# A change to a kernel

A Trainium2 kernel in raw Bass. Each change is traced through the code before it is run; then its result is given, and at the end why.

## The inputs

From the reference program:

~~~python
D_MODEL = 1024
BATCH = 1
SEQ = 512
DEPTH = 1
MIX_WIDTH = D_MODEL
GLA_HEADS = 4
GLA_DV = MIX_WIDTH // 2 // GLA_HEADS
GLA_DK = GLA_DV // 2
GLA_GATE_RANK = 16
GLA_GATE_NORM = 16.0
GLA_CHUNK = 64
SWA_HEAD_DIM = 64
SWA_Q_HEADS = MIX_WIDTH // 2 // SWA_HEAD_DIM
SWA_KV_HEADS = 2
SWA_BLOCK = 128
SWA_WINDOW = 128
REL_BUCKETS = 32
REL_MAX_DIST = 128
D_FF = 4 * D_MODEL
NORM_EPS = 1e-6
COL_SIZES = (
    GLA_HEADS * GLA_DK,
    GLA_HEADS * GLA_DK,
    GLA_HEADS * GLA_DV,
    GLA_HEADS * GLA_DV,
    2 * GLA_GATE_RANK,
    SWA_Q_HEADS * SWA_HEAD_DIM,
    SWA_KV_HEADS * SWA_HEAD_DIM,
    SWA_KV_HEADS * SWA_HEAD_DIM,
)
IN_COLS = int(sum(COL_SIZES))
SPLITS = [int(s) for s in np.cumsum(COL_SIZES)[:-1]]
DEPTH_2 = 2
HEAD_DIM = 64
Q_HEADS = 8
KV_HEADS = 2
GROUP = Q_HEADS // KV_HEADS
ATTN_WIDTH = Q_HEADS * HEAD_DIM
KV_WIDTH = KV_HEADS * HEAD_DIM
WINDOW = 128
BLOCK = 128
POOL_WIDTH = D_MODEL - ATTN_WIDTH
POOL_WINDOWS = (2, 4, 8, 16)
CONV_K = 31
def setup_inputs(seed=0):
    out = dict(first_inputs(seed))
    for name, value in second_inputs(seed + 1).items():
        if name != "x":
            out[name + "_2"] = value
    return out
def setup_inputs(seed=0):
    import zlib
    import numpy as np
    out = dict(_drawn_inputs(seed))
    spreads = {}
    factors = {'gla_norm': 2.888,
     'swa_sink': 64.0,
     'norm_mix_post': 2.937,
     'norm_mlp_pre': 10.244,
     'norm_mlp_post': 13.203,
     'a_sinks_2': 24.874,
     'c_dw_b_2': 15.511,
     'c_ln_b_2': 48.02,
     'pre_norm_2': 2.671,
     'post_norm_2': 11.351,
     'b_pool_scale_2': 3.141,
     'c_ln_g_2': 18.327}
    for name, (base, spread) in spreads.items():
        noise = np.random.default_rng([zlib.crc32(name.encode()), seed]).standard_normal(out[name].shape)
        drawn = base * np.exp(spread * noise) if base else spread * noise
        out[name] = __import__('jax').numpy.asarray(drawn.astype(out[name].dtype))
    for name, factor in factors.items():
        out[name] = (out[name] * factor).astype(out[name].dtype)
    return out
~~~

## The kernel

This version passes the check below. Parts that the changes do not touch are left out, as marked.

~~~python
import numpy as np
import concourse.bass as bass
from concourse import mybir
from contextlib import ExitStack
F32 = mybir.dt.float32
F32R = mybir.dt.float32r
I32 = mybir.dt.int32
ALU = mybir.AluOpType
ACT = mybir.ActivationFunctionType
AX = mybir.AxisListType
P = 128
TOK = 512
NBLK = TOK // P
D = 1024
KT = D // P
CW = 256
FF = 4096
HID = FF // P // 2
EPS = 1e-6
QA, KA, VA, GA, ZA, QS, KS, WIN_COLS = 0, 256, 512, 1024, 1536, 1568, 2080, 2336
AQ, AKV, AGA, AU, AGB, AIN_COLS = 0, 512, 768, 1280, 1792, 2304
GATE_RANK = 16
GLA_C = 64
NCH = TOK // GLA_C
STEPS = NBLK * 4
GATE_NORM = 16.0
QSCALE = 0.125
BAND1 = 3 * P
REPEAT = 16
BAND2 = 2 * P
LGW = BAND1 + 1
POOLW = (2, 4, 8, 16)
BOUNDARY_FILL = 10
PAIRED = 4
UPAD = 16
TAPS = 31
CPAD = TAPS - 1
DVE_TAPS = 18
ACT_TAPS = TAPS - DVE_TAPS
ADDS = ACT_TAPS - 1
TURN_TILES, TURN_CHUNKS = 4, 6
GATE_AT = (2, 5)
TURN_WORK = (((0, 0), (9, 1)), ((3, 2), (12, 3)), ((12, 4),), ((9, 5),))
TURN_AB = {0: 0, 1: 1, 3: 2, 4: 3}
V_PRE1, V_POST1, V_PREM, V_POSTM, V_PRE2A, V_POST2A, V_PRE2B, V_POST2B = [8 * i for i in range(8)]
V_DWB, V_LNG, V_LNB = 64, 72, 80
V_PSC, V_GN, V_BF, V_BB, V_N = 88, 92, 93, 95, 97
C_WIN, C_WOUT, C_UP0, C_DN0, C_UP1, C_DN1 = 0, 10, 14, 22, 30, 38
C_AIN, C_ABOUT, C_CAB, C_COUT, C_END = 46, 55, 59, 71, 75
E_WOUT, E_UP0, E_DN0, E_UP1, E_DN1 = 19, 27, 43, 51, 67
E_AIN, E_ABOUT, E_CAB, E_COUT = 75, 93, 101, 125
SLACK = {}
def t5_bucket_onehot():
    rel = np.arange(-255, 256)
    nb, max_exact = 16, 8
    n = np.abs(rel)
    large = max_exact + (np.log(np.maximum(n, 1).astype(np.float32) / max_exact)
                         / np.log(128 / max_exact) * (nb - max_exact)).astype(np.int32)
    bucket = (rel > 0) * nb + np.where(n < max_exact, n, np.minimum(large, nb - 1))
    hot = np.zeros((33, 512), np.float32)
    seen = n <= 128
    hot[bucket[seen], np.arange(511)[seen]] = 1.0
    hot[32, :511] = ~seen
    return hot
def shape_constants():
    i = np.arange(P)
    same = (i[:, None] // GLA_C) == (i[None, :] // GLA_C)
    fwd = same & (i[:, None] <= i[None, :])
    bwd = same & (i[:, None] >= i[None, :])
    restart = np.broadcast_to((np.arange(TOK) % GLA_C != 0), (P, TOK))
    t = np.arange(16)
    cnt = np.concatenate([w / np.minimum(t + 1, w) for w in POOLW])
    return np.concatenate([np.eye(P), np.ones((P, P)), fwd, bwd, restart,
                           np.broadcast_to(cnt, (P, 64))], axis=1).astype(np.float32)
def alibi_band():
    slopes = np.exp2(-8.0 * np.arange(1, 9, dtype=np.float32) / 8).astype(np.float32)
    dist = (np.arange(P)[:, None] + P - np.arange(BAND2)[None, :]).astype(np.float32)
    bias = -slopes[None, :, None] * dist[:, None, :]
    return np.where(((dist >= 0) & (dist < 128))[:, None, :], bias, np.float32(-1e30)).astype(np.float32)
def vector_rows(given):
    parts = [given["norm_mix_pre"][0], given["norm_mix_post"][0], given["norm_mlp_pre"][0], given["norm_mlp_post"][0],
             given["pre_norm_2"][0], given["post_norm_2"][0], given["pre_norm_2"][1], given["post_norm_2"][1],
             given["c_dw_b_2"][0], given["c_ln_g_2"][0], given["c_ln_b_2"][0], given["b_pool_scale_2"][0],
             given["gla_norm"][0], given["b_gate_fwd"][0], given["b_gate_bwd"][0]]
    return np.concatenate(parts).reshape(V_N, P)
MIX1_LOADS, MIX2_LOADS = 5, 4
class Chain:
    def __init__(self, eng, sem):
        self.eng, self.sem, self.n, self.reg, self.per = eng, sem, 0, None, 0
    def link(self, ins):
        self.n += 1
        ins.then_inc(self.sem, 1)
        self.eng.wait_ge(self.sem, self.n if self.reg is None else self.reg * self.per + self.n)
    def enter(self, reg, per):
        self.reg, self.per, self.start = reg, per, self.n
    def leave(self, trips):
        assert self.n - self.start == self.per, (self.n - self.start, self.per)
        self.n, self.reg = self.start + trips * self.per, None
def block_kernel(nc, a, out):
    ctx = ExitStack()
    with ctx:
        top = [(nc.sbuf_base + 31) // 32 * 32]
        def at(name, shape, offset, dt=F32):
            return nc.alloc_sbuf_tensor_at(name, shape, dt, offset=offset)
        def sb(name, shape, dt=F32):
            size = 4 * int(np.prod(shape[1:]))
            t = at(name, shape, top[0], dt)
            top[0] += (size + 31) // 32 * 32
            return t
        def sem(name):
            return ctx.enter_context(nc.semaphore(name))
# ... lines 112 to 117 left out
        R = sb("R", [P, TOK])
# ... lines 119 to 121 left out
        ident, ones = ident_ones[:, 0:P], ident_ones[:, P:2 * P]
# ... lines 123 to 125 left out
        def arena_alloc(start):
            at_ = [start]
            def take(name, shape, dt=F32):
                t = at(name, shape, at_[0], dt)
                at_[0] += (4 * int(np.prod(shape[1:])) + 31) // 32 * 32
                SLACK[name] = nc.sbuf_usable_end - at_[0]
                return t
            take.pos = at_
            return take
# ... lines 135 to 164 left out
        S = gA("S", [P, 2, 2, NCH, P])
# ... lines 166 to 173 left out
        hid_hi = mA("hid_hi", [P, HID, TOK], F32R)
# ... lines 175 to 212 left out
        tap_rows = at("tap_rows", [TAPS, D], cA.pos[0])
        o_tok = at("o_tok", [P, 2 * NBLK, 512], arena + 4 * KT * TOK)
        acc = ctx.enter_context(nc.psum_tensor("acc", [P, 4, 512], F32))
        psT = ctx.enter_context(nc.psum_tensor("psT", [P, 2, 512], F32))
        ps6 = ctx.enter_context(nc.psum_tensor("ps6", [P, 512], F32))
        ps7 = ctx.enter_context(nc.psum_tensor("ps7", [P, 512], F32))
        psTf = psT[:, :, :].rearrange("p a b -> p (a b)")
        relF_dram = nc.dram_tensor("relF_dram", [8, REPEAT, 512], F32, kind="Internal").ap()
# ... lines 221 to 223 left out
        tile_done = [sem("tile_done0"), sem("tile_done1")]
        evac_done = sem("evac_done")
# ... lines 226 to 229 left out
        taps_ps = sem("taps_ps")
# ... lines 231 to 243 left out
        sq_done = sem("sq_done")
# ... lines 245 to 257 left out
        logits_done = sem("logits_done")
        negmax_done = sem("negmax_done")
        exp_done = sem("exp_done")
        rden_done = sem("rden_done")
        pT_done = sem("pT_done")
        pTs_done = sem("pTs_done")
        pv_done = sem("pv_done")
# ... lines 265 to 269 left out
        gate_ps = sem("gate_ps")
        gx_done = sem("gx_done")
        ln_done = sem("ln_done")
        ls_done = sem("ls_done")
        bb_done = sem("bb_done")
        eb_done = sem("eb_done")
        enb_done = sem("enb_done")
# ... lines 277 to 294 left out
        on_done = sem("on_done")
        silu_done = sem("silu_done")
        og_gated = sem("og_gated")
        zt_done = sem("zt_done")
        zq_done = sem("zq_done")
        hhi_done = sem("hhi_done")
        hlo_done = sem("hlo_done")
        mix2_in = sem("mix2_in")
        upad_set = sem("upad_set")
        pooled_done = sem("pooled_done")
        wsum_done = sem("wsum_done")
        yb_ps = sem("yb_ps")
        o2_done = sem("o2_done")
        ob_done = sem("ob_done")
        silu2_done = sem("silu2_done")
        taps_in = sem("taps_in")
        sig_done = sem("sig_done")
        glu_done = sem("glu_done")
        tapw_done = sem("tapw_done")
        prod_done = sem("prod_done")
        pacc_step = sem("pacc_step")
        pacc_done = sem("pacc_done")
        vacc_step = sem("vacc_step")
        conv_step = sem("conv_step")
        musum_done = sem("musum_done")
# ... lines 320 to 329 left out
        def qdec(d, t):
            return (qdec_f, qa)[d][:, t, :]
        def kint(d, t):
            return (kint_f, ka)[d][:, t, :]
        def kst(d, t):
            return o1[:, 2 * t + d, :].rearrange("p (b n) -> p b n", b=NBLK)
        def attention_unit(k, work):
            steps = [("qk", k)] if k < STEPS else []
            steps += [("transpose", k - 1)] if 1 <= k <= STEPS else []
            steps += [("softmax", k)] if k < STEPS else []
            steps += [("turn", (k - 2) // 4)] if k >= 5 and k % 4 == 1 else []
            return steps + work + ([("pv", k - 1)] if 1 <= k <= STEPS else [])
        def half_tiles(c):
            return [("tile", c, j, h) for j in range(2) for h in range(2)]
        def first_steps(c):
            return [("pair", c), ("evacuate", c, 0), ("evacuate", c, 1), ("split", c + 2),
                    ("evacuate", c + 1, 0), ("evacuate", c + 1, 1), ("split", c + 3),
                    ("tile", c + 2, 0), ("tile", c + 2, 1)]
        def mixer1_steps():
# ... lines 349 to 351 left out
            for c in (4, 5, 6, 7, 8):
                for m, half in enumerate(half_tiles(c)[:2 if c == 8 else 4]):
# ... lines 354 to 357 left out
                        work.insert(0, ("split_lo", c + 1))
                    if c in (6, 7) and m % 2:
                        work.append(("gla_values", 2 * (c - 6) + m // 2))
                    if k >= 7 and k % 3 == 1:
                        work.insert(0, ("gla_keys", (k - 7) // 3))
                    if 3 <= k <= 16:
                        if k <= 14:
                            work.append((("gla_gate", "gla_decay", "gla_scaled")[(k - 3) % 3], (k - 3) // 3))
                    steps += attention_unit(k, work)
                    k += 1
            rest = half_tiles(8)[2:] + half_tiles(9)
# ... lines 369 to 394 left out
        def window(layer, n):
            kbs = [b for b in (range(n - 1, n + 2) if layer == 0 else range(n - 1, n + 1)) if 0 <= b < NBLK]
            return kbs, (kbs[0] - (n - 1)) * P
        LG, PT, SM, SINK, BIAS = (lg1, lg2), (pT1, pT2), (sm1, sm2), (sink1, sink2), (bias1, bias2)
        OQ = (oq1, oq2)
        QH, KH, KX, VT, VTOK, OO = (qs1, q2), (k1, k2), (k1x, k2x), (v1, v2), (v1_tok, v2_tok), (o1, o2)
        def o_tile(layer, hp):
            return (4 if layer == 0 else 0) + hp
        STEPS_OF = (mixer1_steps(), mixer2_steps())
        def before(layer, at, what):
            return sum(step[0] == what for step in STEPS_OF[layer][:at])
        def mixer_tile(c, j):
            if c < C_WOUT:
                e = 2 * c + j if c < 3 else (6 if c == 3 else 2 * c - 1 + j)
                return e, 2 + j if c == 1 else (0 if c == 3 else j)
            return E_AIN + 2 * (c - C_AIN) + j, 2 + j if c == C_AIN + 1 else j
        @block.sync
        def _(sp):
            def wait_slot(c):
                if isinstance(c, int) and c < 2:
                    return
                sp.wait_ge(lo_done, c - 1)
            def load(slot, w, n0, rows0=0, width=CW):
                rows = w[rows0:rows0 + D, :].rearrange("(k p) n -> p k n", p=P)
                for kk in (slice(0, KT // 2), slice(KT // 2, KT)):
                    sp.dma_start(raw[:, slot, kk, 0:width], rows[:, kk, bass.ds(n0, width)])\
                      .then_inc(raw_ready[slot], 16)
            def load_plain(w, c0, n, n0=0):
                with sp.Fori(0, n // 2) as i:
                    for s in range(2):
                        wait_slot(i * 2 + (c0 + s))
                        load((c0 + s) % 2, w, i * (2 * CW) + (n0 + s * CW))
# ... lines 427 to 465 left out
        def _(pe):
            def mm3(dst, hi, lo, x_hi, x_lo, first, last):
                pe.matmul(dst, hi, x_hi, start=first, stop=False)
                pe.matmul(dst, hi, x_lo, start=False, stop=False)
                return pe.matmul(dst, lo, x_hi, start=False, stop=last)
            def w_tiles(slot, k, j):
                return w_hi[:, slot, k, j * P:(j + 1) * P], w_lo[:, slot, k, j * P:(j + 1) * P]
            def keep_clock(n):
                for m in range(n):
                    pe.matmul(psT[:, 1, 0:2 * P], ones[:, :], ident_ones[:, :], start=m == 0, stop=m == n - 1)
            def project_pair(c, e, n, order=range(KT), between={}):
                if e:
                    pe.wait_ge(evac_done, e)
                order = list(order)
                def part(i, k, s):
                    if i == 0:
                        pe.wait_ge(lo_done, c + s + 1)
                    if s == 0 or i >= PAIRED:
                        pe.wait_ge(act_lo_done, 8 * n + i + 1)
                    for j in range(2):
                        last = mm3(acc[:, 2 * s + j, :], *w_tiles((c + s) % 2, k, j),
                                   act_hi[:, k, :], act_lo[:, k, :], i == 0, i == KT - 1)
                        if i == KT - 1:
                            last.then_inc(tile_done[j], 1)
                for i in range(PAIRED):
                    if i in between:
                        between[i]()
                    for s in range(2):
                        part(i, order[i], s)
                for s in range(2):
                    if PAIRED + s in between:
                        between[PAIRED + s]()
                    for i in range(PAIRED, KT):
                        part(i, order[i], s)
            def project_chunks(c, e, order=range(KT)):
                for s in range(2):
                    pe.wait_ge(lo_done, c + (s + 1))
                    for j in range(2):
                        pe.wait_ge(evac_done, e + (2 * s + j - 3))
                        for i, k in enumerate(order):
                            last = mm3(acc[:, 2 * s + j, :], *w_tiles((c_par + s) % 2, k, j),
                                       act_hi[:, k, :], act_lo[:, k, :], i == 0, i == KT - 1)
                        last.then_inc(tile_done[j], 1)
# ... lines 509 to 525 left out
            def token_sums(n):
                pe.wait_ge(sqsum_done, 7 * (n + 1))
                pe.matmul(ps7[:, :], ones[:, :], sq_sum[:, :], start=True, stop=False)
                pe.wait_ge(sq_done, 8 * (n + 1))
                pe.matmul(ps7[:, :], ones[:, :], sq[:, 1, :], start=False, stop=True).then_inc(rsum_done, 1)
# ... lines 531 to 555 left out
            def gla_sum(h):
                pe.wait_ge(ogsq_done, h + 1)
                if h >= 2:
                    pe.wait_ge(rr_done, h - 1)
                elif h == 0:
                    pe.wait_ge(kst_done, 4)
                else:
                    pe.wait_ge(o_done, 4)
                pe.matmul((ps6, ps7)[h % 2][:, :], ones[:, :], sq[:, h % 2, :], start=True, stop=True)\
                  .then_inc(ogsum_done, 1)
            def ps6_free(layer, at):
                pvs, keys = 16 * layer + before(layer, at, "pv"), before(layer, at, "gla_keys")
                if pvs:
                    pe.wait_ge(oq_done, pvs)
                if keys:
                    pe.wait_ge(kst_done, keys)
            def ps7_free(layer, at):
                turns, values = 4 * layer + before(layer, at, "turn"), before(layer, at, "gla_values")
                gates = before(layer, at, "gla_gate")
                pe.wait_ge(vtok_done, layer + 1)
                if turns:
                    pe.wait_ge(o_done, turns)
                if values:
                    pe.wait_ge(vatok_done, values)
                if gates:
                    pe.wait_ge(gx_done, gates)
# ... lines 582 to 734 left out
            for half in range(2):
# ... lines 736 to 742 left out
                with pe.Fori(0, 2) as i:
                    for pair in range(2):
                        for kg in range(2):
                            pe.wait_ge(hlo_done, HID * half + 8 * (kg + 1))
                            pe.wait_ge(lo_done, i * 4 + (c0 + 2 * pair + kg + 1))
                            for j in range(2):
                                bank = 2 * pair + j
                                if kg == 0:
                                    pe.wait_ge(evac_done, i * 4 + (e0 + bank - 3))
                                for k in range(KT):
                                    last = mm3(acc[:, bank, :], *w_tiles(kg, k, j), hid_hi[:, 8 * kg + k, :],
                                               hid_lo[:, 8 * kg + k, :], kg == 0 and k == 0, kg == 1 and k == KT - 1)
                                last.then_inc(tile_done[j], 1)
            token_sums(3)
            keep_clock(BOUNDARY_FILL)
# ... lines 758 to 762 left out
            token_sums(5)
            keep_clock(BOUNDARY_FILL)
            c_par = C_CAB
            pe.wait_ge(taps_in, 16)
            for k in range(KT):
                last = pe.transpose(ps6[:, k * TAPS:(k + 1) * TAPS], tap_rows[:, k * P:(k + 1) * P],
                                    ident[0:TAPS, 0:TAPS])
            last.then_inc(taps_ps, 1)
            project_pair(C_CAB, E_CAB, 5, between={PAIRED: lambda: token_sums(6)})
            with pe.Fori(0, TURN_CHUNKS - 1) as i:
                project_chunks(i * 2 + (C_CAB + 2), i * 4 + (E_CAB + 4))
            for k in range(KT):
# ... lines 775 to 780 left out
            for k in range(KT):
                pe.wait_ge(sq_done, 8 * 7 + k + 1)
                pe.matmul(ps7[:, :], ones[:, :], sq[:, k % 2, :], start=k == 0, stop=k == KT - 1)\
                  .then_inc(sqsum_done if k < KT - 1 else rsum_done, 1)
# ... lines 785 to 799 left out
        def _(pool):
# ... lines 801 to 806 left out
            def sum_squares(n):
                for k in range(KT - 1):
                    pool.wait_ge(sq_done, 8 * n + k + 1)
                    if k == 0:
                        if n >= 1:
                            pool.wait_ge(rsum_done, n)
                        pool.tensor_copy(sq_sum[:, :], sq[:, k % 2, :]).then_inc(sqsum_done, 1)
                    else:
                        pool.wait_ge(sqsum_done, 7 * n + k)
                        pool.tensor_tensor(sq_sum[:, :], sq_sum[:, :], sq[:, k % 2, :], ALU.add)\
                            .then_inc(sqsum_done, 1)
            def split(c):
                pool.wait_ge(hi_done, c + 1)
                pool.wait_ge(lo_done, c)
                pool.tensor_tensor(w_lo[:, c % 2, :, :], raw[:, c % 2, :, :], w_hi[:, c % 2, :, :].bitcast(F32),
                                   ALU.subtract).then_inc(lo_done, 1)
# ... lines 823 to 875 left out
                def gated(t):
                    pool.wait_ge(sig_done, i * TURN_TILES + (t + 1))
                    pool.wait_ge(conv_step, i * TURN_TILES + (max(t - 1, 0) + 1))
                    pool.tensor_tensor(glu[:, t % 2, CPAD:], ab[:, 0, :], ab[:, 1, :], ALU.mult).then_inc(glu_done, 1)
# ... lines 880 to 902 left out
        def _(act):
            chain = Chain(act, act_step)
            def exp_ln_tables():
                nc.scalar.preload_act_table_set("natural_log_exp_and_others")
# ... lines 907 to 911 left out
            def split(c):
                slot = (c if isinstance(c, int) else c_par) % 2
                if isinstance(c, int):
                    act.wait_ge(raw_ready[slot], 32 * (c // 2 + 1))
                    if c >= 2:
                        act.wait_ge(tile_done[1], c - 1)
                else:
                    act.wait_ge(raw_ready[slot], c * 16 + 16 * (2 - slot))
                    act.wait_ge(tile_done[1], c - 1)
                if isinstance(c, int) and c == 3:
                    act.activation(w_hi[:, slot, :, 0:P], raw[:, slot, :, 0:P], ACT.Copy).then_inc(hi_done, 1)
                else:
                    act.activation(w_hi[:, slot, :, :], raw[:, slot, :, :], ACT.Copy).then_inc(hi_done, 1)
            def square(n, k, src):
                if k >= 2 or (k == 0 and n >= 1):
                    act.wait_ge(sqsum_done, 7 * n + max(k - 1, 0))
                elif n >= 1:
                    act.wait_ge(rsum_done, n)
                act.activation(sq[:, k % 2, :], src, ACT.Square).then_inc(sq_done, 1)
            def token_scale(n, src=None):
                act.wait_ge(rsum_done, n + 1)
                chain.link(act.activation(R[:, :], ps7[:, :], ACT.Ln, bias=eps[:, 0:1], scale=1.0 / D))
                act.activation(R[:, :], R[:, :], ACT.Exp, scale=-0.5).then_inc(r_done, 1)
            def boundary(n, gain):
                for k in range(KT):
                    act.wait_ge(resid_done, 8 * n + k + 1 if n else KT)
                    if n == 0 and k == 0:
                        split(1)
                    act.activation(act_hi[:, k, :], resid[:, k, :], ACT.Copy, scale=vec[:, gain + k:gain + k + 1])\
                       .then_inc(act_hi_done, 1)
                    square((0, 2, 4, 6)[n], k, resid[:, k, :])
            def halves(tensor, order, wait):
                for k in order:
                    wait(act, k)
                    act.activation(act_hi[:, k, :], tensor[:, k, :], ACT.Copy).then_inc(act_hi_done, 1)
            def mixer_step_act(layer, step):
# ... lines 948 to 951 left out
                elif what == "keys_values":
                    act.wait_ge(evac_done, 6 if layer == 0 else E_AIN + 6)
                    act.activation(KX[layer][64:128, :], KH[layer][0:64, :], ACT.Copy).then_inc(kx_done, 1)
                    act.activation(KX[layer][0:64, :], KH[layer][64:128, :], ACT.Copy).then_inc(kx_done, 1)
# ... lines 956 to 1028 left out
            def head_scale(h):
                rr = (bb, eb)[h % 2]
                act.wait_ge(ogsum_done, h + 1)
                if h >= 2:
                    act.wait_ge(on_done, h - 1)
                chain.link(act.activation(rr[:, :], (ps6, ps7)[h % 2][:, :], ACT.Ln, bias=eps[:, 0:1], scale=1.0 / P))
                act.activation(rr[:, :], rr[:, :], ACT.Exp, scale=-0.5).then_inc(rr_done, 1)
# ... lines 1036 to 1040 left out
            act.wait_ge(relf_ps, 1)
            act.activation(relF[:, :], ps6[0:8, :], ACT.Copy).then_inc(relf_sb, 1)
            act.wait_ge(relf_sb, 1)
            act.dma_start(relF_dram, relF[:, :].rearrange("h (r n) -> h r n", r=1).to_broadcast([8, REPEAT, TOK]))\
               .then_inc(relf_out, 16)
            act.wait_ge(relf_out, 16)
            for group in range(P // REPEAT):
                act.dma_start(bias1[group * REPEAT:(group + 1) * REPEAT, :, :],
                              bass.AP(relF_dram.tensor, P - 1 - group * REPEAT,
                                      [[TOK - 1, REPEAT], [REPEAT * TOK, 8], [1, BAND1]])).then_inc(bias1_in, 16)
            act.dma_start(sink1[:, :], bass.AP(a["swa_sink"].tensor, 0, [[0, P], [1, 8]])).then_inc(mix1_in, 16)
            act.dma_start(masks[:, :, :], a["shapes"][:, 2 * P:4 * P].rearrange("p (d n) -> p d n", d=2))\
               .then_inc(mix1_in, 16)
# ... lines 1054 to 1063 left out
            exp_ln_tables()
            halves(o1, (0, 1, 2, 3), lambda e, k: e.wait_ge(og_gated, k + 1))
            c_par = 0
            def plain_turns(c0, turns, last=True):
                nonlocal c_par
                c_par = c0 + 1
                with act.Fori(0, turns) as i:
                    for s in range(2):
                        c_par = c0 + s + 1
                        split(i * 2 + (c0 + s + 1))
            def squares_of_y(n, e, k0=0):
                for k in range(KT):
                    act.wait_ge(evac_done, e + k + 1)
                    square(n, k, y[:, k, :])
            def out_squares(n, c, e):
                for k in range(KT):
                    if k in (0, 2, 4) and c + 2 + k // 2 < C_END:
                        split(c + 2 + k // 2)
                    act.wait_ge(evac_done, e + k + 1)
                    square(n, k, y[:, k, :])
                if c + 5 < C_END:
                    split(c + 5)
            out_squares(1, C_WOUT, E_WOUT)
# ... lines 1087 to 1089 left out
            for half in range(2):
                cu, cd = (C_UP0, C_DN0) if half == 0 else (C_UP1, C_DN1)
                peeled = half == 0
                m0 = HID * half
                e_off = (E_UP0 if half == 0 else E_UP1 - HID)
                def up_tile(h_slot, idx, hid_ap, static_idx):
                    act.wait_ge(evac_done, idx + (e_off + 1))
                    if static_idx is None or static_idx >= 2:
                        act.wait_ge(hlo_done, idx - 1)
                    act.activation(zq[:, h_slot, :], zt[:, h_slot, :], ACT.Square).then_inc(zq_done, 1)
                    act.wait_ge(zq_done, idx + 1)
                    act.wait_ge(eps_set, 1)
                    act.activation(hid_ap, zq[:, h_slot, :], ACT.Copy).then_inc(hhi_done, 1)
                first = 0
                if half == 0:
                    for s in range(2):
                        if s == 0:
                            split(cu + 2)
                        for j in range(2):
                            up_tile(j, 2 * s + j, hid_hi[:, 2 * s + j, :], 2 * s + j)
                    first = 1
                else:
                    c_par = cu
                with act.Fori(0, 4 - first) as i:
                    for s in range(2):
                        c_par = cu + s + 1
                        split(i * 2 + (cu + 2 * first + s + 1))
                        for j in range(2):
                            up_tile(j, i * 4 + (m0 + 4 * first + 2 * s + j),
                                    hid_hi[:, bass.ds(i * 4 + (4 * first + 2 * s + j), 1), :], None)
                if half == 0:
                    plain_turns(cd, 4)
                else:
                    for p in range(4):
                        split(cd + 2 * p + 1)
                        split(cd + 2 * p + 2)
                        for j in range(2):
                            act.wait_ge(evac_done, E_DN1 + 2 * p + j + 1)
                            square(3, 2 * p + j, y[:, 2 * p + j, :])
                    split(C_AIN + 1)
            token_scale(3)
            act.dma_start(sink2[:, :], bass.AP(a["a_sinks_2"].tensor, 0, [[0, P], [1, 8]])).then_inc(mix2_in, 16)
            act.dma_start(bias2[:, :, :], a["alibi"]).then_inc(mix2_in, 16)
            act.dma_start(pw[:, :, :], a["b_pool_w_2"][0].rearrange("g c d -> c g d")).then_inc(mix2_in, 16)
            act.dma_start(wcnt[:, :, :], a["shapes"][:, 4 * P + TOK:4 * P + TOK + 64]
                          .rearrange("p (g n) -> p g n", g=4)).then_inc(mix2_in, 16)
            boundary(2, V_PRE2A)
            token_scale(4)
            for step in STEPS_OF[1]:
                mixer_step_act(1, step)
            out_squares(5, C_ABOUT, E_ABOUT)
            token_scale(5)
            act.dma_start(tap_rows[:, :], a["c_dw_w_2"][0, :, 0, :]).then_inc(taps_in, 16)
            act.wait_ge(taps_ps, 1)
            act.activation(taps[:, :, :], ps6[:, 0:KT * TAPS].rearrange("p (k t) -> p k t", k=KT), ACT.Copy)\
               .then_inc(taps_done, 1)
            boundary(3, V_PRE2B)
            token_scale(6)
            with act.Fori(0, 2) as i:
                for t in range(TURN_TILES):
                    work = [(x * ACT_TAPS // DVE_TAPS, s) for x, s in TURN_WORK[t]]
                    for m in range(ACT_TAPS):
                        for x, s in work:
                            if m == (x + 3 if x else 0) and s in TURN_AB:
                                act.wait_ge(evac_done, i * (2 * TURN_CHUNKS) + (E_CAB + 2 * s + 2))
                                act.activation(ab[:, 1, :], ab[:, 1, :], ACT.Sigmoid).then_inc(sig_done, 1)
                            if m == (x + 1 if x else 0):
# ... lines 1157 to 1164 left out
                        act.activation(prod[:, (g + 4) % 4, :], glu[:, t % 2, DVE_TAPS + m:DVE_TAPS + m + TOK],
                                       ACT.Copy, scale=tapw[:, t, DVE_TAPS + m:DVE_TAPS + m + 1])\
                           .then_inc(prod_done, 1)
            act.wait_ge(evac_done, E_COUT)
            act.activation(gate[:, :, :], gate[:, :, :], ACT.Silu).then_inc(gsilu_done, 1)
            exp_ln_tables()
            act.wait_ge(musum_done, 1)
            act.activation(mu[:, :], ps6[:, :], ACT.Copy, scale=1.0 / D).then_inc(mu_done, 1)
            for k in range(KT):
                act.wait_ge(cen_done, k + 1)
# ... lines 1175 to 1192 left out
        def _(dve):
            chain = Chain(dve, dve_step)
            c_par = 0
            def split(c):
                slot = (c if isinstance(c, int) else c_par) % 2
                cols = slice(0, P) if isinstance(c, int) and c == 3 else slice(0, CW)
                dve.wait_ge(hi_done, c + 1)
                dve.tensor_tensor(w_lo[:, slot, :, cols], raw[:, slot, :, cols],
                                  w_hi[:, slot, :, cols].bitcast(F32), ALU.subtract).then_inc(lo_done, 1)
            def evac_scaled(c, j, bank, dst, rows=P):
                dve.wait_ge(tile_done[j], c + 1)
                dve.tensor_tensor(dst, acc[0:rows, bank, :], R[0:rows, :], ALU.mult).then_inc(evac_done, 1)
            def lo_of_scaled(n, k, gain):
                dve.wait_ge(act_hi_done, 8 * (0, 2, 3, 5)[n] + k + 1)
                dve.scalar_tensor_tensor(out=act_lo[:, k, :], in0=resid[:, k, :],
                                         scalar=vec[:, gain + k:gain + k + 1],
                                         in1=act_hi[:, k, :].bitcast(F32), op0=ALU.mult, op1=ALU.subtract)\
                   .then_inc(act_lo_done, 1)
            def boundary(n, post, gain, tmp):
                for k in range(KT):
                    if k == 0:
                        dve.wait_ge(r_done, 2 * n)
                    slot = k % 2 if n < 4 else k % 4
                    if n == 4 and k % 2:
                        dve.wait_ge(ty_done, k // 2 + 1)
                    else:
                        chain.link(dve.tensor_tensor(tmp[:, slot, :], y[:, k, :], R[:, :], ALU.mult))
                    dve.scalar_tensor_tensor(out=resid[:, k, :], in0=tmp[:, slot, :],
                                             scalar=vec[:, post + k:post + k + 1], in1=resid[:, k, :],
                                             op0=ALU.mult, op1=ALU.add).then_inc(resid_done, 1)
                    if gain is not None and k >= 1:
                        lo_of_scaled(n, k - 1, gain)
                if gain is not None:
                    lo_of_scaled(n, KT - 1, gain)
            def lower_halves(tensor, order, n, first):
                for m, k in enumerate(order):
                    dve.wait_ge(act_hi_done, 8 * n + first + m + 1)
                    dve.tensor_tensor(act_lo[:, k, :], tensor[:, k, :], act_hi[:, k, :].bitcast(F32), ALU.subtract)\
                       .then_inc(act_lo_done, 1)
# ... lines 1232 to 1268 left out
            def mixer_step_dve(layer, step):
# ... lines 1270 to 1360 left out
                elif what == "gla_A":
                    for d in range(2):
# ... lines 1363 to 1368 left out
                        dve.copy_predicated(Am[:, i % 2, d, :].rearrange("p (m c) -> p m c", c=P), mask,
                                            acc[:, 2 + d, :].rearrange("p (m c) -> p m c", c=P)).then_inc(Am_done, 1)
                elif what == "gla_sum" and i >= 1:
                    gla_normed(i - 1)
# ... lines 1373 to 1400 left out
            def gla_normed(h):
                dve.wait_ge(rr_done, h + 1)
                dve.tensor_tensor(o1[:, h, :], o1[:, h, :], (bb, eb)[h % 2][:, :], ALU.mult).then_inc(on_done, 1)
            def out_tiles(c, e):
                for k in range(KT):
                    if k in (0, 2, 4) and c + 2 + k // 2 < C_END:
                        split(c + 2 + k // 2)
                    dve.wait_ge(tile_done[k % 2], c + k // 2 + 1)
                    dve.tensor_copy(y[:, k, :], acc[:, k % 4, :]).then_inc(evac_done, 1)
            split(0)
            for m in range(2 * NBLK):
                b, g = m // 2, m % 2
                dve.wait_ge(xT_done, m + 1)
                dve.tensor_copy(resid[:, 4 * g:4 * g + 4, b * P:(b + 1) * P],
                                acc[:, m % 4, :].rearrange("p (k n) -> p k n", k=4)).then_inc(resid_done, 1)
            dve.wait_ge(vec_done, 1)
            dve.wait_ge(resid_done, KT)
# ... lines 1418 to 1430 left out
                if h >= 1:
                    lower_halves(o1, (h - 1,), 1, 4 + h - 1)
            lower_halves(o1, (3,), 1, 7)
            out_tiles(C_WOUT, E_WOUT)
            boundary(1, V_POST1, V_PREM, ty)
            dve.wait_ge(r_done, 3)
            def up_tile(j, bank, c, e, m, hid_ap, ring_free):
                dve.wait_ge(tile_done[j], c + 1)
                if ring_free is not None:
                    dve.wait_ge(zq_done, ring_free)
                dve.scalar_tensor_tensor(out=zt[:, j, :], in0=acc[:, bank, :], scalar=0.0, in1=R[:, :],
                                         op0=ALU.max, op1=ALU.mult).then_inc(evac_done, 1)
            for half in range(2):
                cu, cd = (C_UP0, C_DN0) if half == 0 else (C_UP1, C_DN1)
                eu, ed = (E_UP0, E_DN0) if half == 0 else (E_UP1, E_DN1)
                first = 1 if half == 0 else 0
                if half == 0:
                    split(cu + 2)
                    for m in range(4):
                        up_tile(m % 2, m, cu + m // 2, eu + m, m, None, m - 1 if m >= 2 else None)
                        dve.wait_ge(hhi_done, m + 1)
                        dve.tensor_tensor(hid_lo[:, m, :], zq[:, m % 2, :], hid_hi[:, m, :].bitcast(F32), ALU.subtract)\
                           .then_inc(hlo_done, 1)
                with dve.Fori(0, 4 - first) as i:
                    for s in range(2):
                        c_par = cu + s + 1
                        split(i * 2 + (cu + 2 * first + s + 1))
                        for j in range(2):
                            m = i * 4 + (HID * half + 4 * first + 2 * s + j)
                            mh = i * 4 + (4 * first + 2 * s + j)
                            up_tile(j, 2 * s + j, i * 2 + (cu + 2 * first + s), None, m, None, m - 1)
                            dve.wait_ge(hhi_done, m + 1)
                            dve.tensor_tensor(hid_lo[:, bass.ds(mh, 1), :], zq[:, j:j + 1, :],
                                              hid_hi[:, bass.ds(mh, 1), :].bitcast(F32), ALU.subtract)\
                               .then_inc(hlo_done, 1)
                with dve.Fori(0, 2) as i:
                    for pair in range(2):
# ... lines 1468 to 1470 left out
                        for j in range(2):
                            t = i * 4 + (2 * pair + j)
                            dve.wait_ge(tile_done[j], i * 4 + (cd + 2 * pair + 2))
                            yt = y[:, bass.ds(t, 1), :]
                            bank = acc[:, 2 * pair + j:2 * pair + j + 1, :]
                            if half == 0:
                                dve.tensor_scalar(yt, bank, 1.0, None, ALU.mult).then_inc(evac_done, 1)
                            else:
                                dve.tensor_tensor(yt, bank, yt, ALU.add).then_inc(evac_done, 1)
            boundary(2, V_POSTM, V_PRE2A, ty_e)
            for step in STEPS_OF[1]:
                mixer_step_dve(1, step)
            out_tiles(C_ABOUT, E_ABOUT)
            boundary(3, V_POST2A, V_PRE2B, ty_c)
            dve.wait_ge(r_done, 7)
            dve.wait_ge(taps_done, 1)
            dve.memset(vacc[:, 0, 0:1], 0.0).then_inc(conv_step, 1)
            dve.memset(vacc[:, 1, 0:1], 0.0).then_inc(prod_done, 1)
            with dve.Fori(0, 2) as i:
                def chunk_out(s):
                    c = C_CAB + s
                    for j in range(2):
                        dve.wait_ge(tile_done[j], i * TURN_CHUNKS + (c + 1))
                        bank = acc[:, (2 * s + j) % 4:(2 * s + j) % 4 + 1, :]
                        R3 = R[:, :].rearrange("p (a n) -> p a n", a=1)
# ... lines 1496 to 1499 left out
                        else:
                            dst = gate[:, bass.ds(i * 4 + (2 * GATE_AT.index(s) + j), 1), :]
                        dve.tensor_tensor(dst, bank, R3, ALU.mult).then_inc(evac_done, 1)
                dve.wait_ge(prod_done, i * (TURN_TILES * ACT_TAPS) + 1)
                dve.tensor_copy(tapw[:, :, 0:TAPS], taps[:, bass.ds(i * TURN_TILES, TURN_TILES), :])\
# ... lines 1505 to 1557 left out
                    dve.wait_ge(act_hi_done, 8 * 6 + m + 1)
                    dve.tensor_tensor(act_lo[:, m, :], yc[:, m % 2, :], act_hi[:, m, :].bitcast(F32), ALU.subtract)\
                       .then_inc(act_lo_done, 1)
            out_tiles(C_COUT, E_COUT)
            dve.wait_ge(r_done, 9)
            boundary(4, V_POST2B, None, ty_c)
            for f in range(1, 2 * NBLK, 2):
                dve.wait_ge(fT_done, f + 1)
                dve.tensor_copy(o_tok[:, f, :], acc[:, f % 4, :]).then_inc(fo_done[1], 1)
_INS = ["x", "norm_mix_pre", "w_in", "w_gate_up_fwd", "b_gate_fwd", "w_gate_up_bwd", "b_gate_bwd", "gla_norm",
        "swa_sink", "rel_bias", "w_out", "norm_mix_post", "norm_mlp_pre", "w_up", "w_down", "norm_mlp_post",
        "pre_norm_2", "post_norm_2", "a_w_in_2", "a_sinks_2", "b_pool_w_2", "b_pool_scale_2", "ab_w_out_2",
        "c_w_in_2", "c_dw_w_2", "c_dw_b_2", "c_ln_g_2", "c_ln_b_2", "c_w_out_2"]
def kernel(**inputs):
# ... lines 1572 to 1580 left out
    for name, v in given.items():
        arrays[f"in_{name}_dram"] = v
        args[name] = nc.dram_tensor(f"in_{name}_dram", v.shape, _mybir.dt.from_np(v.dtype), kind="ExternalInput").ap()
    out = nc.dram_tensor("out_0_dram", (1, TOK, D), F32, kind="ExternalOutput").ap()
# ... lines 1585 to 1588 left out
~~~

## The check

Each version is built for the chip and then run in the instruction-level simulator with its race detector on. The run must end, and the outputs must be finite and agree with the reference within bounds. A version can fail by a data race, a semaphore race, a deadlock, NaN or inf, wrong values, a read of memory that it has not written, or a refusal by the build. The simulator fills memory that was never written with NaN and refuses most reads of bytes that still belong to an earlier tile. The race detector takes semaphore waits and drains, with what follows from them, as order. Queue order serves between TensorE's matmuls and transposes, except in the row-tile case below; on another engine it does not order a compute instruction's write after an earlier compute instruction's read, whatever the distance. It also counts as data races, when nothing orders them, two engines on one PSUM bank and 32-partition quadrant, reads included; two matmuls from different row tiles of one tiling mode into one bank and quadrant; and two Pool instructions in which different Q7 cores both read or both write the same 16 partitions, the cores being counted from each operand's start partition. A wait on an engine's compute instruction covers its earlier compute instructions. Most reads of SBUF or PSUM bytes last written under another tensor's name are refused, padding included.

## Change 1, to the kernel above

~~~diff
--- before.py
+++ after.py
@@ -19,7 +19,6 @@
 EPS = 1e-6
 QA, KA, VA, GA, ZA, QS, KS, WIN_COLS = 0, 256, 512, 1024, 1536, 1568, 2080, 2336
 AQ, AKV, AGA, AU, AGB, AIN_COLS = 0, 512, 768, 1280, 1792, 2304
-GATE_RANK = 16
 GLA_C = 64
 NCH = TOK // GLA_C
 STEPS = NBLK * 4
@@ -30,7 +29,7 @@
 BAND2 = 2 * P
 LGW = BAND1 + 1
 POOLW = (2, 4, 8, 16)
-BOUNDARY_FILL = 10
+BOUNDARY_FILL = 8
 PAIRED = 4
 UPAD = 16
 TAPS = 31
@@ -49,7 +48,6 @@
 C_AIN, C_ABOUT, C_CAB, C_COUT, C_END = 46, 55, 59, 71, 75
 E_WOUT, E_UP0, E_DN0, E_UP1, E_DN1 = 19, 27, 43, 51, 67
 E_AIN, E_ABOUT, E_CAB, E_COUT = 75, 93, 101, 125
-SLACK = {}
 def t5_bucket_onehot():
     rel = np.arange(-255, 256)
     nb, max_exact = 16, 8
@@ -128,7 +126,6 @@
             def take(name, shape, dt=F32):
                 t = at(name, shape, at_[0], dt)
                 at_[0] += (4 * int(np.prod(shape[1:])) + 31) // 32 * 32
-                SLACK[name] = nc.sbuf_usable_end - at_[0]
                 return t
             take.pos = at_
             return take
@@ -258,7 +255,6 @@
         logits_done = sem("logits_done")
         negmax_done = sem("negmax_done")
         exp_done = sem("exp_done")
-        rden_done = sem("rden_done")
         pT_done = sem("pT_done")
         pTs_done = sem("pTs_done")
         pv_done = sem("pv_done")
@@ -270,7 +266,6 @@
         gate_ps = sem("gate_ps")
         gx_done = sem("gx_done")
         ln_done = sem("ln_done")
-        ls_done = sem("ls_done")
         bb_done = sem("bb_done")
         eb_done = sem("eb_done")
         enb_done = sem("enb_done")
@@ -295,7 +290,6 @@
         on_done = sem("on_done")
         silu_done = sem("silu_done")
         og_gated = sem("og_gated")
-        zt_done = sem("zt_done")
         zq_done = sem("zq_done")
         hhi_done = sem("hhi_done")
         hlo_done = sem("hlo_done")
@@ -304,7 +298,6 @@
         pooled_done = sem("pooled_done")
         wsum_done = sem("wsum_done")
         yb_ps = sem("yb_ps")
-        o2_done = sem("o2_done")
         ob_done = sem("ob_done")
         silu2_done = sem("silu2_done")
         taps_in = sem("taps_in")
@@ -313,7 +306,6 @@
         tapw_done = sem("tapw_done")
         prod_done = sem("prod_done")
         pacc_step = sem("pacc_step")
-        pacc_done = sem("pacc_done")
         vacc_step = sem("vacc_step")
         conv_step = sem("conv_step")
         musum_done = sem("musum_done")
@@ -358,11 +350,11 @@
                         work.insert(0, ("split_lo", c + 1))
                     if c in (6, 7) and m % 2:
                         work.append(("gla_values", 2 * (c - 6) + m // 2))
-                    if k >= 7 and k % 3 == 1:
-                        work.insert(0, ("gla_keys", (k - 7) // 3))
-                    if 3 <= k <= 16:
-                        if k <= 14:
-                            work.append((("gla_gate", "gla_decay", "gla_scaled")[(k - 3) % 3], (k - 3) // 3))
+                    if k >= 8 and k % 3 == 2:
+                        work.insert(0, ("gla_keys", (k - 8) // 3))
+                    if 4 <= k <= 16:
+                        if k <= 15:
+                            work.append((("gla_gate", "gla_decay", "gla_scaled")[(k - 4) % 3], (k - 4) // 3))
                     steps += attention_unit(k, work)
                     k += 1
             rest = half_tiles(8)[2:] + half_tiles(9)
@@ -763,12 +755,13 @@
             token_sums(5)
             keep_clock(BOUNDARY_FILL)
             c_par = C_CAB
-            pe.wait_ge(taps_in, 16)
-            for k in range(KT):
-                last = pe.transpose(ps6[:, k * TAPS:(k + 1) * TAPS], tap_rows[:, k * P:(k + 1) * P],
-                                    ident[0:TAPS, 0:TAPS])
-            last.then_inc(taps_ps, 1)
-            project_pair(C_CAB, E_CAB, 5, between={PAIRED: lambda: token_sums(6)})
+            def turn_taps():
+                pe.wait_ge(taps_in, 16)
+                for k in range(KT):
+                    last = pe.transpose(ps6[:, k * TAPS:(k + 1) * TAPS], tap_rows[:, k * P:(k + 1) * P],
+                                        ident[0:TAPS, 0:TAPS])
+                last.then_inc(taps_ps, 1)
+            project_pair(C_CAB, E_CAB, 5, between={PAIRED: lambda: token_sums(6), PAIRED + 1: turn_taps})
             with pe.Fori(0, TURN_CHUNKS - 1) as i:
                 project_chunks(i * 2 + (C_CAB + 2), i * 4 + (E_CAB + 4))
             for k in range(KT):
@@ -928,7 +921,7 @@
                 elif n >= 1:
                     act.wait_ge(rsum_done, n)
                 act.activation(sq[:, k % 2, :], src, ACT.Square).then_inc(sq_done, 1)
-            def token_scale(n, src=None):
+            def token_scale(n):
                 act.wait_ge(rsum_done, n + 1)
                 chain.link(act.activation(R[:, :], ps7[:, :], ACT.Ln, bias=eps[:, 0:1], scale=1.0 / D))
                 act.activation(R[:, :], R[:, :], ACT.Exp, scale=-0.5).then_inc(r_done, 1)
@@ -1064,23 +1057,23 @@
             exp_ln_tables()
             halves(o1, (0, 1, 2, 3), lambda e, k: e.wait_ge(og_gated, k + 1))
             c_par = 0
-            def plain_turns(c0, turns, last=True):
+            def plain_turns(c0, turns):
                 nonlocal c_par
                 c_par = c0 + 1
                 with act.Fori(0, turns) as i:
                     for s in range(2):
                         c_par = c0 + s + 1
                         split(i * 2 + (c0 + s + 1))
-            def squares_of_y(n, e, k0=0):
-                for k in range(KT):
-                    act.wait_ge(evac_done, e + k + 1)
-                    square(n, k, y[:, k, :])
             def out_squares(n, c, e):
                 for k in range(KT):
                     if k in (0, 2, 4) and c + 2 + k // 2 < C_END:
                         split(c + 2 + k // 2)
-                    act.wait_ge(evac_done, e + k + 1)
-                    square(n, k, y[:, k, :])
+                    if k < KT - 1:
+                        act.wait_ge(evac_done, e + k + 1)
+                        square(n, k, y[:, k, :])
+                    else:
+                        act.wait_ge(tile_done[1], c + 4)
+                        square(n, k, acc[:, 3, :])
                 if c + 5 < C_END:
                     split(c + 5)
             out_squares(1, C_WOUT, E_WOUT)
@@ -1092,9 +1085,9 @@
                 peeled = half == 0
                 m0 = HID * half
                 e_off = (E_UP0 if half == 0 else E_UP1 - HID)
-                def up_tile(h_slot, idx, hid_ap, static_idx):
+                def up_tile(h_slot, idx, hid_ap, ring_used):
                     act.wait_ge(evac_done, idx + (e_off + 1))
-                    if static_idx is None or static_idx >= 2:
+                    if ring_used:
                         act.wait_ge(hlo_done, idx - 1)
                     act.activation(zq[:, h_slot, :], zt[:, h_slot, :], ACT.Square).then_inc(zq_done, 1)
                     act.wait_ge(zq_done, idx + 1)
@@ -1106,7 +1099,7 @@
                         if s == 0:
                             split(cu + 2)
                         for j in range(2):
-                            up_tile(j, 2 * s + j, hid_hi[:, 2 * s + j, :], 2 * s + j)
+                            up_tile(j, 2 * s + j, hid_hi[:, 2 * s + j, :], 2 * s + j >= 2)
                     first = 1
                 else:
                     c_par = cu
@@ -1116,7 +1109,7 @@
                         split(i * 2 + (cu + 2 * first + s + 1))
                         for j in range(2):
                             up_tile(j, i * 4 + (m0 + 4 * first + 2 * s + j),
-                                    hid_hi[:, bass.ds(i * 4 + (4 * first + 2 * s + j), 1), :], None)
+                                    hid_hi[:, bass.ds(i * 4 + (4 * first + 2 * s + j), 1), :], True)
                 if half == 0:
                     plain_turns(cd, 4)
                 else:
@@ -1128,23 +1121,23 @@
                             square(3, 2 * p + j, y[:, 2 * p + j, :])
                     split(C_AIN + 1)
             token_scale(3)
+            boundary(2, V_PRE2A)
+            token_scale(4)
             act.dma_start(sink2[:, :], bass.AP(a["a_sinks_2"].tensor, 0, [[0, P], [1, 8]])).then_inc(mix2_in, 16)
             act.dma_start(bias2[:, :, :], a["alibi"]).then_inc(mix2_in, 16)
             act.dma_start(pw[:, :, :], a["b_pool_w_2"][0].rearrange("g c d -> c g d")).then_inc(mix2_in, 16)
             act.dma_start(wcnt[:, :, :], a["shapes"][:, 4 * P + TOK:4 * P + TOK + 64]
                           .rearrange("p (g n) -> p g n", g=4)).then_inc(mix2_in, 16)
-            boundary(2, V_PRE2A)
-            token_scale(4)
             for step in STEPS_OF[1]:
                 mixer_step_act(1, step)
             out_squares(5, C_ABOUT, E_ABOUT)
             token_scale(5)
             act.dma_start(tap_rows[:, :], a["c_dw_w_2"][0, :, 0, :]).then_inc(taps_in, 16)
+            boundary(3, V_PRE2B)
+            token_scale(6)
             act.wait_ge(taps_ps, 1)
             act.activation(taps[:, :, :], ps6[:, 0:KT * TAPS].rearrange("p (k t) -> p k t", k=KT), ACT.Copy)\
                .then_inc(taps_done, 1)
-            boundary(3, V_PRE2B)
-            token_scale(6)
             with act.Fori(0, 2) as i:
                 for t in range(TURN_TILES):
                     work = [(x * ACT_TAPS // DVE_TAPS, s) for x, s in TURN_WORK[t]]
@@ -1401,11 +1394,13 @@
             def gla_normed(h):
                 dve.wait_ge(rr_done, h + 1)
                 dve.tensor_tensor(o1[:, h, :], o1[:, h, :], (bb, eb)[h % 2][:, :], ALU.mult).then_inc(on_done, 1)
-            def out_tiles(c, e):
+            def out_tiles(c, n):
                 for k in range(KT):
                     if k in (0, 2, 4) and c + 2 + k // 2 < C_END:
                         split(c + 2 + k // 2)
                     dve.wait_ge(tile_done[k % 2], c + k // 2 + 1)
+                    if k == KT - 1:
+                        dve.wait_ge(sq_done, 8 * (n + 1))
                     dve.tensor_copy(y[:, k, :], acc[:, k % 4, :]).then_inc(evac_done, 1)
             split(0)
             for m in range(2 * NBLK):
@@ -1431,10 +1426,10 @@
                 if h >= 1:
                     lower_halves(o1, (h - 1,), 1, 4 + h - 1)
             lower_halves(o1, (3,), 1, 7)
-            out_tiles(C_WOUT, E_WOUT)
+            out_tiles(C_WOUT, 1)
             boundary(1, V_POST1, V_PREM, ty)
             dve.wait_ge(r_done, 3)
-            def up_tile(j, bank, c, e, m, hid_ap, ring_free):
+            def up_tile(j, bank, c, ring_free):
                 dve.wait_ge(tile_done[j], c + 1)
                 if ring_free is not None:
                     dve.wait_ge(zq_done, ring_free)
@@ -1447,7 +1442,7 @@
                 if half == 0:
                     split(cu + 2)
                     for m in range(4):
-                        up_tile(m % 2, m, cu + m // 2, eu + m, m, None, m - 1 if m >= 2 else None)
+                        up_tile(m % 2, m, cu + m // 2, m - 1 if m >= 2 else None)
                         dve.wait_ge(hhi_done, m + 1)
                         dve.tensor_tensor(hid_lo[:, m, :], zq[:, m % 2, :], hid_hi[:, m, :].bitcast(F32), ALU.subtract)\
                            .then_inc(hlo_done, 1)
@@ -1458,7 +1453,7 @@
                         for j in range(2):
                             m = i * 4 + (HID * half + 4 * first + 2 * s + j)
                             mh = i * 4 + (4 * first + 2 * s + j)
-                            up_tile(j, 2 * s + j, i * 2 + (cu + 2 * first + s), None, m, None, m - 1)
+                            up_tile(j, 2 * s + j, i * 2 + (cu + 2 * first + s), m - 1)
                             dve.wait_ge(hhi_done, m + 1)
                             dve.tensor_tensor(hid_lo[:, bass.ds(mh, 1), :], zq[:, j:j + 1, :],
                                               hid_hi[:, bass.ds(mh, 1), :].bitcast(F32), ALU.subtract)\
@@ -1480,7 +1475,7 @@
             boundary(2, V_POSTM, V_PRE2A, ty_e)
             for step in STEPS_OF[1]:
                 mixer_step_dve(1, step)
-            out_tiles(C_ABOUT, E_ABOUT)
+            out_tiles(C_ABOUT, 5)
             boundary(3, V_POST2A, V_PRE2B, ty_c)
             dve.wait_ge(r_done, 7)
             dve.wait_ge(taps_done, 1)
@@ -1558,7 +1553,7 @@
                     dve.wait_ge(act_hi_done, 8 * 6 + m + 1)
                     dve.tensor_tensor(act_lo[:, m, :], yc[:, m % 2, :], act_hi[:, m, :].bitcast(F32), ALU.subtract)\
                        .then_inc(act_lo_done, 1)
-            out_tiles(C_COUT, E_COUT)
+            out_tiles(C_COUT, 8)
             dve.wait_ge(r_done, 9)
             boundary(4, V_POST2B, None, ty_c)
             for f in range(1, 2 * NBLK, 2):
~~~

### Trace

1. The diff in order.
- `GATE_RANK`, `SLACK` and five semaphores removed; `BOUNDARY_FILL` 10 to 8 (psT bank 1).
- `mixer1_steps`: `gla_keys` and the gate/decay/scaled steps move one unit later (ps6, ps7, `kst`).
- PE: the tap transposes (ps6, `tap_rows`) move into `between[PAIRED + 1]`.
- ACT: `token_scale` and `plain_turns` lose arguments; `squares_of_y` is gone.
- `out_squares`: the k=7 square reads `acc[:, 3, :]` after `tile_done[1]`.
- `up_tile` signatures on ACT and DVE; four `mix2_in` DMAs move behind `boundary(2)` and `token_scale(4)`; the `taps_ps` wait and taps copy move behind `boundary(3)` and `token_scale(6)`.
- DVE `out_tiles(c, n)`: k=7 waits `sq_done` 8(n+1).

2. Removed names. No printed line uses the five semaphores, `SLACK`, `GATE_RANK` or `squares_of_y` after the change. Uses in unprinted lines are not assumed. `keep_clock(8)` has start at m=0 and stop at m=7, so its group still opens and closes.

3. Schedule shift. Five values of c give 4+4+4+4+2 = 18 units. The initial k is in an unprinted line; with 0, k ends at 17, which agrees with `turn` 3, due at k=17. Old keys: 7, 10, 13, 16. New keys: 8, 11, 14, 17, indices 0 to 3. Old gate group: 3 to 14. New: 4 to 15, index (k-4)//3 from 0 to 3. The last key therefore uses the very last unit, and all four exist. `gla_sum` needs `kst_done` 4, which is reachable.

4. Do keys still follow their scaled step? Scaled t was at 5+3t with keys at 7+3t; now they are at 6+3t and 8+3t. Against the next gate (6, now 7) the relation is also unchanged, and keys still go in front of decay t+1. What changes is the interleaving with attention, tiles and `gla_values`.

5. ps6 under the new interleaving. At k=17 the `before` count gives pvs=16, so PE waits `oq_done` 16, produced by the pv of unit 16 whose steps come earlier. `gla_sum` h=0 then waits `kst_done` 4, the new last reader of ps6. At k=14 the count is pvs=13 (pv 0..12 in units 1..13) and keys=2; both lie earlier. Both waits are recomputed from the list, so the shift cannot leave a stale constant here.

6. ps7. Gates are at 4, 7, 10, 13, turns at 5, 9, 13, 17 and values at 9, 11, 13, 15. At k=13 the order is turn 2, tile, values 2, gate 3. Before gate 3: turns=3, values=3, gates=3, each waited in `ps7_free`. `gla_sum` h=1 waits `o_done` 4, whose turn is at k=17, after every gate and value. The step bodies are partly left out; their private waits are not judged.

7. The k=7 square on ACT. `act.wait_ge(tile_done[1], c + 4)` equals DVE's count for k=7, c + 7//2 + 1 = c+4. With c=55 that is 59; with c=71 it is 75. Bank is 7%4=3. ScalarE may read PSUM fp32 and the values are those that would have been copied to y.

8. Do ACT and DVE meet in bank 3? The skill page on PSUM says that even two readers on one bank and quadrant collide. DVE's copy of k=7 now waits `sq_done` 8(n+1): 16 for n=1, 48 for n=5, 72 for n=8. The eighth square of group n is the bank-3 read, and its increment comes at completion. DVE's earlier bank-3 copy (k=3) precedes the PE rewrite that raised `tile_done[1]` to c+4. PE's next write to bank 3 waits on `evac_done` for n=1 and n=5 and on `resid_done` for n=8, in each case after the DVE copy. No two meet.

9. Can that be a cycle? Square 7 waits `sqsum_done` 7n+6, raised by Pool after square 5; square 6 waits `evac_done` e+7, raised by DVE's k=6 copy. Neither needs copy 7. DVE's splits at k=0,2,4 need ACT splits issued before the corresponding squares. For n=8 the ACT call is in unprinted lines; group numbers 0,2,4,6 (boundary), 1,3,5 and PE's `8 * 7` fit 8 for the last, along with `r_done` 9.

10. What went with the dropped `evac_done` e+8? Formerly `r_done` implied that y[:, 7, :] was written. Now `r_done` follows only the PSUM read, so readers of y[:, 7] need another order. In `boundary(1)` and `boundary(3)` DVE itself reads it at k=7. The k=0 `chain.link` waits on a DVE instruction issued after the copy, and such a wait covers the copy. The k=0 read is of y[:, 0], covered by `evac_done` e+7 through ACT.

11. `boundary(4)` is sharper: odd k takes tmp from another engine via `ty_done`, so some engine reads y[:, 7, :]. Is it ordered after DVE's copy? The producer is not printed. The slot is k%4, so k=7 refills slot 3, which DVE read for k=3 in the instruction raising `resid_done`. A refill without a race needs a wait on that DVE instruction, or a later one, and it lies after copy 7 and after the k=0 and k=2 links. k=1,3,5 read parts covered by e+7. The reuse order that the printed slots demand closes this, though the wait itself is unprinted.

12. R: `token_scale` overwrites it with no wait for copy 7, but `out_tiles` does not read R, and all earlier DVE reads precede `evac_done` e+7. `act_hi` is next written after `resid_done`, which follows copy 7. w_hi in `split(c + 5)` keeps its own `tile_done` wait at c+4.

13. Taps. Keys of `between` are 4 and 5: `token_sums(6)` runs before the s=0 tail, `turn_taps` before the s=1 tail. ACT issues the `tap_rows` DMA, then `boundary(3)` and `token_scale(6)`, and only then waits `taps_ps`. `token_scale(6)` needs `rsum_done` 7, issued by PE before the transposes. DVE waits `r_done` 7, then `taps_done` 1; PE's next blocking wait on DVE, `evac_done` in `project_chunks`, lies after `turn_taps`. No cycle.

14. Does removing the early `taps_ps` wait expose ACT's writes? `square(6, 0)` waits `sqsum_done` 42 and `square(6, 1)` waits `rsum_done` 6, covering both sq slots. `act_hi` is covered through `resid_done` 25. ps6 holds the transposes alone until DVE passes `taps_done`; `token_sums(6)` uses ps7. `tap_rows` starts at `cA.pos[0]`, past the conv arena's tensors, so `ty_c` writes in `boundary(3)` do not reach it. 8*31*4 = 992 bytes stay within one bank.

15. Moved `mix2_in` DMAs: still four increments of 16, equal to `MIX2_LOADS`. Later issue only adds order after older uses of the bytes. `boundary(2)` needs `resid_done` and `token_scale(4)` needs `rsum_done` 5, neither printed as depending on `mix2_in`.

16. `up_tile`: ACT's condition becomes 2s+j >= 2 or True, equal to before. DVE's calls pass `m - 1` as `ring_free` in fourth place. Same waits.

17. Weighing: the riskiest new access is the ACT read of bank 3 and the uncovered y[:, 7] behind it. `dve.wait_ge(sq_done, 8 * (n + 1))` closes the first; the chain links and slot reuse close the second. What remains open is only in unprinted steps. The forecast is that the version passes.

Verdict before the run: it passes the check (chance of passing: 83 in 100).

### Result

The version passed the check.

## Why change 1 passed

A near version deadlocked:

~~~text
DeadlockException: Deadlock detected!
simulate(): machine quiescent with 13 timeline(s) still parked — deadlock:
  The program has branches, so an instruction said to be still to come may never run.
  Core 0: PE is stuck at I-1411 (EventSemaphore, just before kernel.py:679): kst_done (Sem167) is 3 and must be >= 4. Everything found on this core that adds to it has run; ACT I-5178 (Activation, kernel.py:1000) is the last in program order.
  Core 0: DVE is stuck at I-6717 (EventSemaphore, just before kernel.py:1353): dS_done (Sem169) is 0 and must be >= 1. PE I-1440 (Matmult, kernel.py:679) would add 1, but comes 29 instructions after I-1411, where PE is stuck; 1 more i
~~~

From that version to this one (the hunks that bear on the fault; 25 others are left out):

~~~diff
--- before.py
+++ after.py
@@ -359,9 +351,9 @@
                     if c in (6, 7) and m % 2:
                         work.append(("gla_values", 2 * (c - 6) + m // 2))
-                    if k >= 9 and k % 3 == 0:
-                        work.insert(0, ("gla_keys", (k - 9) // 3))
-                    if 5 <= k <= 16:
-                        if k <= 16:
-                            work.append((("gla_gate", "gla_decay", "gla_scaled")[(k - 5) % 3], (k - 5) // 3))
+                    if k >= 8 and k % 3 == 2:
+                        work.insert(0, ("gla_keys", (k - 8) // 3))
+                    if 4 <= k <= 16:
+                        if k <= 15:
+                            work.append((("gla_gate", "gla_decay", "gla_scaled")[(k - 4) % 3], (k - 4) // 3))
                     steps += attention_unit(k, work)
                     k += 1
~~~

The weak place is the shifted schedule in `mixer1_steps`, because `gla_keys` exists only for units that the loop reaches. Chunks 4 to 7 give four units each and chunk 8 gives two, so there are 18. Their start at 0 is not printed, but it agrees with the message.

`if k >= 8 and k % 3 == 2` puts keys at units 8, 11, 14 and 17, with indices 0 to 3, so the fourth falls on the last unit. Its scaled step is at 15, still before it.

The near version had `if k >= 9 and k % 3 == 0`: units 9, 12 and 15, while the fourth would need unit 18. Only three keys steps are emitted. The message says the same: `kst_done` is 3, PE needs 4, and everything found that adds to it has run. DVE waits for `dS_done`, which a PE matmul behind that wait would raise; it is a consequence. The PE wait stands in left-out lines.

The deciding rule comes from the code and the message: a wait for a fixed total needs increments that add up to it. The other risk, ACT and DVE both reading PSUM bank 3, is closed by `dve.wait_ge(sq_done, 8 * (n + 1))`. No run of a version that has ACT's read of bank 3 without that wait is shown.

On a chip. No chip run of this version is shown, and a pass in the simulator leaves that open.

The trace in hindsight. The forecast was right. Step 3 decided it: four keys steps, the last at 17, against a need for `kst_done` 4.

Step 13 is false where it says "PE's next blocking wait on DVE, `evac_done` in `project_chunks`". `pe.wait_ge(lo_done, c + (s + 1))` comes first, for 62. The printed splits of DVE and of Pool both raise `lo_done`, and the lines that split chunk 61 are left out. It too follows `turn_taps`, so the conclusion stands.

Steps 9, 11 and 14 rest partly on left-out lines: the last ACT call, the `ty_done` producer, and the layout below `tap_rows`. Step 3 assumes the start of k. The pass settles, for the simulator, that no race is found on y[:, 7], ps6 or bank 3. Step 17 names bank 3 the riskiest and passes over the unit count.

To carry over. When pipeline steps selected by conditions on a loop index are moved later, list the units at which each step is emitted up to the last index, and compare the count with every wait that asks for a fixed total.
